# A change to a kernel

A Trainium2 kernel in Tile. Each change is traced through the code before it is run; then its result is given, and at the end why.

## The inputs

From the reference program:

~~~python
D_MODEL = 1024
BATCH = 1
SEQ = 1024
DEPTH = 2
GRID_W = 64
CTX_LEN = 256
HEAD_DIM = 64
RWKV_HEADS = 6
GQA_Q_HEADS = 6
GQA_KV_HEADS = 2
GQA_REP = GQA_Q_HEADS // GQA_KV_HEADS
NA_HEADS = 4
RWKV_W = RWKV_HEADS * HEAD_DIM
GQA_W = GQA_Q_HEADS * HEAD_DIM
GQA_KV_W = GQA_KV_HEADS * HEAD_DIM
NA_W = NA_HEADS * HEAD_DIM
D_MIX = RWKV_W + GQA_W + NA_W
DECAY_RANK = 32
ICLR_RANK = 32
RWKV_CONV_W = 3 * RWKV_W + 2 * DECAY_RANK + 2 * ICLR_RANK
RWKV_SPLIT = (RWKV_W, 2 * RWKV_W, 3 * RWKV_W, 3 * RWKV_W + 2 * DECAY_RANK)
_SPLIT_SIZES = (RWKV_CONV_W, RWKV_W, GQA_W, GQA_KV_W, GQA_KV_W, GQA_W, NA_W, NA_W, NA_W, NA_W)
D_IN = sum(_SPLIT_SIZES)
SPLIT_POINTS = tuple(int(s) for s in np.cumsum(_SPLIT_SIZES)[:-1])
Q_BLOCK = 128
NA_WIN_ROWS = 8
NA_WIN_COLS = 16
ROPE_THETA = 10000.0
DEEPNORM_ALPHA = (2 * DEPTH) ** 0.25
DEEPNORM_BETA = (8 * DEPTH) ** -0.25
LN_EPS = 1e-5
RMS_EPS = 1e-6
GN_EPS = 64e-5
kernel_name = 'hymba_style_rwkv7_gqa_natten_dit'
def setup_inputs(seed: int = 0) -> dict:
    key = jax.random.key(seed)
    ks = jax.random.split(key, 24)
    def n(k, shape):
        return jax.random.normal(k, shape, jnp.float32)
    inv_d = D_MODEL ** -0.5
    return {
        'x': n(ks[0], (BATCH, SEQ, D_MODEL)),
        'c': n(ks[1], (BATCH, D_MODEL)),
        'ctx': n(ks[2], (BATCH, CTX_LEN, D_MODEL)),
        'c_ctx': n(ks[3], (D_MODEL,)),
        'w_mod': n(ks[4], (DEPTH, D_MODEL, 3 * D_MODEL)) * (0.5 * inv_d),
        'b_mod': 0.01 * n(ks[5], (DEPTH, 3 * D_MODEL)),
        'w_in': n(ks[6], (DEPTH, D_MODEL, D_IN)) * inv_d,
        'w_out': n(ks[7], (DEPTH, D_MIX, D_MODEL)) * (DEEPNORM_BETA * D_MIX ** -0.5),
        'rwkv_conv': jnp.array([0.25, 0.5, 0.25], jnp.float32)[None, :, None]
                     + 0.05 * n(ks[8], (DEPTH, 3, RWKV_CONV_W)),
        'decay_w0': n(ks[9], (DEPTH, 2, RWKV_W)),
        'decay_w2': 0.1 * n(ks[10], (DEPTH, 2, DECAY_RANK, RWKV_W)),
        'iclr_a0': 0.5 * n(ks[11], (DEPTH, 2, RWKV_W)),
        'iclr_a2': 0.1 * n(ks[12], (DEPTH, 2, ICLR_RANK, RWKV_W)),
        'rwkv_k_k': 0.85 + 0.05 * n(ks[13], (DEPTH, RWKV_W)),
        'rwkv_k_a': 1.0 + 0.05 * n(ks[14], (DEPTH, RWKV_W)),
        'rwkv_r_k': 0.1 * n(ks[15], (DEPTH, RWKV_HEADS, HEAD_DIM)),
        'rwkv_gn_g': 1.0 + 0.05 * n(ks[16], (DEPTH, RWKV_W)),
        'rwkv_gn_b': 0.01 * n(ks[17], (DEPTH, RWKV_W)),
        'gqa_q_norm': 1.0 + 0.05 * n(ks[18], (DEPTH, HEAD_DIM)),
        'gqa_k_norm': 1.0 + 0.05 * n(ks[19], (DEPTH, HEAD_DIM)),
        'na_rpb': 0.1 * n(ks[20], (DEPTH, NA_HEADS, 2 * NA_WIN_ROWS - 1, 2 * NA_WIN_COLS - 1)),
        'ln_g': 1.0 + 0.05 * n(ks[21], (DEPTH, D_MODEL)),
        'ln_b': 0.01 * n(ks[22], (DEPTH, D_MODEL)),
    }
def setup_inputs(seed=0):
    import zlib
    import numpy as np
    out = dict(_drawn_inputs(seed))
    spreads = {}
    factors = {'ctx': 8.0,
     'c_ctx': 5.728,
     'b_mod': 8.0,
     'decay_w2': 8.0,
     'iclr_a0': 3.971,
     'iclr_a2': 4.967,
     'rwkv_k_k': 29.394,
     'rwkv_k_a': 8.0,
     'rwkv_r_k': 2.894,
     'rwkv_gn_g': 8.0,
     'rwkv_gn_b': 64.0,
     'gqa_q_norm': 8.0,
     'gqa_k_norm': 8.0,
     'na_rpb': 64.0,
     'ln_b': 3.888}
    for name, (base, spread) in spreads.items():
        noise = np.random.default_rng([zlib.crc32(name.encode()), seed]).standard_normal(out[name].shape)
        drawn = base * np.exp(spread * noise) if base else spread * noise
        out[name] = __import__('jax').numpy.asarray(drawn.astype(out[name].dtype))
    for name, factor in factors.items():
        out[name] = (out[name] * factor).astype(out[name].dtype)
    return out
~~~

## The kernel

This version passes the check below. Parts that the changes do not touch are left out, as marked.

~~~python
from contextlib import ExitStack
import numpy as np
import concourse.bass as bass
import concourse.tile as tile
from concourse import mybir
F32 = mybir.dt.float32
F32R = mybir.dt.float32r
AF = mybir.ActivationFunctionType
ALU = mybir.AluOpType
AX = mybir.AxisListType
PSUM = bass.MemoryType.PSUM
DRAM = bass.MemoryType.DRAM
D = 1024
T = 1280
TC = 256
TL = 1024
DEPTH = 2
NM = 29
KT = 8
# ... lines 20 to 27 left out
M_R, M_K, M_V, M_DA, M_RG = (0, 1, 2), (3, 4, 5), (6, 7, 8), 9, (10, 11, 12)
M_AQ, M_AK, M_AV, M_AG = (13, 14, 15), 16, 17, (18, 19, 20)
M_NQ, M_NK, M_NV, M_NG = (21, 22), (23, 24), (25, 26), (27, 28)
PC_W, PC_KK, PC_KA, PC_RK, PC_GG, PC_GB, PC_A0, PC_QN, PC_KN, PC_LG, PC_LB, NPC = (
    0, 30, 33, 36, 39, 42, 45, 51, 52, 53, 61, 69)
def grouped(t, out=False):
    return t.rearrange("p (g r c) -> p r g c" if out else "p (r g c) -> p r g c", g=8, c=8)
def body(tc, a):
    nc = tc.nc
    st = ExitStack()
    const = st.enter_context(tc.tile_pool(name="const", bufs=1))
    dram = st.enter_context(tc.tile_pool(name="dram", bufs=1, space=DRAM))
    def cload(name, shape, eng):
        t = const.tile(shape, F32, tag="c_" + name, name="c_" + name)
        eng.dma_start(out=t, in_=a[name])
        return t
    silu = cload("c_col", [128, KT, 2], nc.sync)
    ident = cload("ident", [128, 128], nc.gpsimd)
# ... lines 46 to 53 left out
    for i, e in enumerate((64 * RMS_EPS, RMS_EPS, GN_EPS, LN_EPS / ALPHA ** 2)):
        nc.vector.memset(eps[:, i:i + 1], e)
    dp = const.tile([128, DEPTH, 16], F32, tag="dp", name="dp")
    for l in range(DEPTH):
        nc.vector.tensor_scalar(out=dp[:, l, 0:3], in0=pp[:, l, PC_KA:PC_KA + 3], scalar1=0.5, scalar2=None, op0=ALU.mult)
        nc.vector.tensor_scalar(out=dp[:, l, 3:6], in0=pp[:, l, PC_KA:PC_KA + 3], scalar1=-0.5, scalar2=1.0, op0=ALU.mult, op1=ALU.add)
# ... lines 60 to 62 left out
    nc.scalar.activation(out=sg, in_=silu, func=AF.Tanh, scale=0.5)
    nc.vector.tensor_scalar(out=sg, in0=sg, scalar1=0.5, scalar2=0.5, op0=ALU.mult, op1=ALU.add)
# ... lines 65 to 70 left out
    def mod_out(pt, l, g):
        mo = mods[l][:, 8 * g:8 * g + 8, :]
        nc.vector.tensor_tensor(out=mo, in0=pt, in1=bmod[:, l, 8 * g:8 * g + 8].unsqueeze(2).to_broadcast([128, 8, 2]), op=ALU.add)
        if g == 1:
            nc.vector.tensor_scalar(out=mo, in0=mo, scalar1=1.0, scalar2=None, op0=ALU.add)
    def mod_spread(groups, pool, psum):
# ... lines 77 to 83 left out
        for i, (l, g, k) in enumerate(todo):
# ... lines 85 to 90 left out
            else:
                nc.vector.tensor_tensor(out=acc, in0=acc, in1=pm[:, 0:256], op=ALU.add)
            if i + 1 < len(todo):
                nxt = mod_load(pool, *todo[i + 1])
            yield
            if k == KT - 1:
                pt = psum.tile([128, 512], F32, tag="st", name="pt")[:, 0:16].rearrange("p (m j) -> p m j", j=2)
                for m in range(8):
                    q, c = 32 * (m // 2), 128 * (m % 2)
                    nc.tensor.matmul(out=pt[:, m, :], lhsT=acc[:, c:c + 128], rhs=ident[:, q:q + 2], start=True, stop=True)
                mod_out(pt, l, g)
                yield
# ... lines 103 to 110 stand in the diff
    vt_d = dt_("vt_d", [T, 384])
    dd_d = dt_("dd_d", [128, T])
    ls_d = dt_("ls_d", [2, 128, 4, 3, 32])
    inv_d = dt_("inv_d", [2, 128, 2, 12, 32])
    yg_d = dt_("yg_d", [8, 128, T])
    x2_d = dt_("x2_d", [128, KT, T])
    y_d = dt_("y_d", [2, T, 384])
    zs_d = dt_("zs_d", [2, 98, T], F32R)
    def open_h(l):
        s1 = ExitStack()
        hp = s1.enter_context(tc.tile_pool(name=f"h{l}", bufs=1, side="right", reuse_waits="tile"))
        hhi = hp.tile([128, KT, T], F32R, tag="hhi", name="hhi")
        hlo = hp.tile([128, KT, T], F32R, tag="hlo", name="hlo")
        return s1, hhi, hlo
    def make_h(cf, hd, b, x, tmp, eng, ks=range(KT)):
        s1, hhi, hlo = hd
        sl = slice(256 * b, 256 * b + 256)
        for k in ks:
            sc, sh = cf[k]
            nc.scalar.activation(out=hhi[:, k, sl], in_=x[:, k], func=AF.Identity, scale=sc, bias=sh)
            nc.vector.tensor_scalar(out=tmp[:, k], in0=x[:, k], scalar1=sc, scalar2=sh, op0=ALU.mult, op1=ALU.add)
        kr = slice(ks[0], ks[-1] + 1)
        eng.tensor_tensor(out=hlo[:, kr, sl], in0=tmp[:, kr], in1=hhi[:, kr, sl], op=ALU.subtract)
    def load_weights(l, wp, m, bufs):
        nk = KT // 2
        src = a["win"][l, m].rearrange("p (k c) -> p k c", k=KT)
        w = []
        for i in range(2):
            wf = wp.tile([128, nk, 128], F32, tag="wf", name="wf", bufs=2 if bufs > 3 else 1)
            nc.sync.dma_start(out=wf, in_=src[:, nk * i:nk * (i + 1)])
            wh = wp.tile([128, nk, 128], F32R, tag="wh", name="wh", bufs=bufs)
            wl = wp.tile([128, nk, 128], F32R, tag="wl", name="wl", bufs=bufs)
            nc.scalar.copy(wh, wf)
            nc.gpsimd.tensor_tensor(out=wl, in0=wf, in1=wh, op=ALU.subtract)
            w += [(wh[:, k], wl[:, k]) for k in range(nk)]
        return w
    def first_weights(l, later=False):
        sw = ExitStack()
        wp = sw.enter_context(tc.tile_pool(name=f"w{l}", bufs=2, reuse_waits="tile"))
        load = lambda: [load_weights(l, wp, m, 5) for m in (M_DA, M_K[0])]
        if later:
            return sw, wp, load
        with tc.high_priority(offset=200):
            return sw, wp, load()
    def layer_proj(l, hd, fw, lay, mid):
        last = l == DEPTH - 1
        s1, hhi, hlo = hd
        sw, wp, wfirst = fw
        wps = [wp]
        s2 = ExitStack()
        sp = s2.enter_context(tc.tile_pool(name=f"s{l}", bufs=2, reuse_waits="tile"))
        lay.update(lowrank(l, const, s2.enter_context(tc.tile_pool(name=f"aw{l}", bufs=1, reuse_waits="tile"))))
        aw = lay["aw"]
        op_ = s1.enter_context(tc.tile_pool(name=f"o{l}", bufs=2, side="right", reuse_waits="tile"))
        pj = s1.enter_context(tc.tile_pool(name=f"pj{l}", bufs=3, space=PSUM, side="right"))
        sq_ = ExitStack()
        pq = sq_.enter_context(tc.tile_pool(name=f"pq{l}", bufs=4, space=PSUM))
        def load_w(m):
            return load_weights(l, wps[-1], m, 5 if len(wps) == 1 else 3)
        def block(w, b, evac, pool=None):
            t0, n = BLK[b]
            ps = pj.tile([128, 512], F32, tag="pj", name="pj") if pool is None else pool.tile([128, 512], F32, tag="pq", name="pf")
            for k, (wh, wl) in enumerate(w):
# ... lines 174 to 181 left out
        def conv_raw():
            raw = sp.tile([128, 1283], F32, tag="raw", name="raw")
            for c in (0, 257, 1282):
                nc.gpsimd.memset(raw[:, c:c + 1], 0.0)
            def ev(b, ps):
                t0, n = GAP[b]
                nc.scalar.copy(raw[:, 1 + t0:1 + t0 + n], ps)
            return raw, ev
        def conv(m, raw, tag, blocks=(0, 1, 2)):
            o = sp.tile([128, 1281], F32, tag=tag, name=tag)
            c0, c1 = (0, 1281) if 0 in blocks else (257, 1281)
            w = [pp[:, l, PC_W + 10 * i + m:PC_W + 10 * i + m + 1] for i in range(3)]
            nc.vector.tensor_scalar(out=o[:, c0:c1], in0=raw[:, c0 + 1:c1 + 1], scalar1=w[1], scalar2=None, op0=ALU.mult)
            nc.vector.scalar_tensor_tensor(out=o[:, c0:c1], in0=raw[:, c0:c1], scalar=w[0], in1=o[:, c0:c1], op0=ALU.mult, op1=ALU.add)
            nc.vector.scalar_tensor_tensor(out=o[:, c0:c1], in0=raw[:, c0 + 2:c1 + 2], scalar=w[2], in1=o[:, c0:c1], op0=ALU.mult, op1=ALU.add)
            return o
        def conv_proj(m, tag, blocks=(0, 1, 2)):
            raw, ev = conv_raw()
            proj(m, ev, blocks)
            return conv(m, raw, tag, blocks)
        def spill(dst, src, blocks=(0, 1, 2)):
            if 0 in blocks:
                nc.sync.dma_start(out=dst[:, 0:TC], in_=src[:, 0:TC])
            nc.sync.dma_start(out=dst[:, TC:T], in_=src[:, 257:1281])
        blks = (1, 2) if last else (0, 1, 2)
        allb = (0, 1, 2)
        first = [(m, w, conv_raw()) for m, w in zip((M_DA, M_K[0]), wfirst)]
        for b in (1, 2, 0) if l else (0, 1, 2):
            for m, w, (raw, ev) in first:
                block(w, b, ev, None if m == M_DA else pq)
        o9 = conv(M_DA, first[0][2][0], "k")
# ... lines 213 to 215 left out
        for i in range(4):
            stg = sp.tile([128, T], F32, tag=("kkh", "rv")[i % 2], name="stg", bufs=1)
            for j in range(3):
                nc.sync.dma_start(out=stg[32 * j:32 * j + 32, :], in_=dd_d[32 * i:32 * i + 32, :])
            if i < 2:
                d = sp.tile([98, T], F32R, tag="v", name="zstk")
                nc.vector.memset(stg[96:98, :], 1.0)
                nc.scalar.copy(d, stg[0:98, :])
            else:
                d = sp.tile([96, T], F32R, tag=f"astk{i}", name="astk", bufs=1)
                astk.append(d)
                nc.scalar.copy(d, stg[0:96, :])
            nc.vector.tensor_tensor(out=d[64:96, :], in0=stg[64:96, :], in1=d[64:96, :], op=ALU.subtract)
            if i < 2:
                nc.gpsimd.dma_start(out=zs_d[i], in_=d)
        for c in range(3):
            k = conv_proj(M_K[c], "k") if c else conv(M_K[0], first[1][2][0], "k")
            kkh = sp.tile([128, 1281], F32, tag="kkh", name="kkh", bufs=1)
            nc.scalar.activation(out=kkh, in_=k, func=AF.Square, scale=pp[:, l, PC_KK + c:PC_KK + c + 1])
            r = conv_proj(M_R[c], "r", blks)
            spill(rw_d[0, c], r, blks)
            rv = sp.tile([128, 1281], F32, tag="rv", name="rv", bufs=1)
            nc.gpsimd.memset(rv[:, 256:257], 1.0)
            for b in allb:
# ... lines 240 to 247 left out
            nc.scalar.activation(out=kkh, in_=rv, func=AF.Copy, scale=0.5)
            bonus = []
            for b in allb:
                t0, n = GAP[b]
                u0 = BLK[b][0]
                p1 = sp.tile([128, 512], F32, tag="p1", name="p1", bufs=3)
                p2 = sp.tile([128, 512], F32, tag="p2", name="p2")
# ... lines 255 to 257 left out
                for d in range(2):
                    ps = pq.tile([128, 512], F32, tag="pq", name="psa")
                    nc.tensor.matmul(out=ps[:, :n], lhsT=aw[d][0:96, 128 * c:128 * c + 128], rhs=astk[d][:, u0:u0 + n], start=True, stop=True)
                    th = sp.tile([128, 512], F32, tag=f"th{d}", name="th")
                    nc.scalar.activation(out=th[:, :n], in_=ps[:, :n], func=AF.Tanh, scale=0.5, bias=dp[:, l, 6 + 3 * d + c:7 + 3 * d + c])
                    kd = sp.tile([128, 512], F32, tag=f"kd{d}", name="kd")
                    nc.gpsimd.tensor_tensor(out=kd[:, :n], in0=th[:, :n], in1=p2[:, :n], op=ALU.mult)
                    nc.gpsimd.tensor_tensor(out=kd[:, :n], in0=kd[:, :n], in1=p1[:, :n], op=ALU.add)
                    nc.vector.scalar_tensor_tensor(out=th[:, :n], in0=th[:, :n], scalar=1.0, in1=kkh[:, t0:t0 + n], op0=ALU.add, op1=ALU.mult)
                    nc.sync.dma_start(out=rw_d[2 + d, c, :, u0:u0 + n], in_=kd[:, :n])
                    nc.sync.dma_start(out=rw_d[4 + d, c, :, u0:u0 + n], in_=th[:, :n])
                    kds.append(kd)
                if b in blks:
                    nc.gpsimd.tensor_tensor(out=p1[:, :n], in0=kds[0][:, :n], in1=kds[1][:, :n], op=ALU.add)
                    nc.vector.scalar_tensor_tensor(out=p1[:, :n], in0=r[:, t0:t0 + n], scalar=pp[:, l, PC_RK + c:PC_RK + c + 1], in1=p1[:, :n], op0=ALU.mult, op1=ALU.mult)
                    bonus.append((b, p1))
            v = conv_proj(M_V[c], "v")
            for g in range(3):
                tts = range(4 * g, min(4 * g + 4, 10))
                pt = pq.tile([128, 4, 128], F32, tag="pq", name="pt")
                for j, tt in enumerate(tts):
                    c0 = 128 * tt + (1 if tt >= 2 else 0)
                    nc.tensor.transpose(pt[:, j, :], v[:, c0:c0 + 128], ident)
                vt = sp.tile([128, 4, 128], F32, tag="vt", name="vt")
                n = len(tts)
                nc.scalar.copy(vt[:, :n, :], pt[:, :n, :])
                nc.sync.dma_start(out=vt_d[512 * g:512 * g + 128 * n, 128 * c:128 * c + 128].rearrange("(j p) c -> p j c", p=128),
                                  in_=vt[:, :n, :])
            for b, p1 in bonus:
                t0, n = GAP[b]
                u0 = BLK[b][0]
                p2 = sp.tile([128, 512], F32, tag="p2", name="p2")
# ... lines 290 to 293 left out
        s2.close()
        s3 = ExitStack()
        sp = s3.enter_context(tc.tile_pool(name=f"t{l}", bufs=2, reuse_waits="tile"))
        rope = []
        def qk_proj(m, gcol, e, sc, dst, blocks):
            raw = sp.tile([128, T], F32, tag="qr", name="qr")
            sq = sp.tile([128, T], F32, tag="sq", name="sq")
            lo = 0 if 0 in blocks else TC
            def ev(b, ps):
                t0, n = BLK[b]
                nc.scalar.activation(out=sq[:, t0:t0 + n], in_=ps, func=AF.Square)
                nc.scalar.activation(out=raw[:, t0:t0 + n], in_=ps, func=AF.Copy, scale=gcol)
            proj(m, ev, blocks)
            for b in blocks:
# ... lines 308 to 310 left out
                nc.scalar.activation(out=sq[:, t0:t0 + n], in_=ps[:, :n], func=AF.Sqrt, scale=sc, bias=eps[:, e:e + 1])
            nc.vector.reciprocal(sq[:, lo:], sq[:, lo:])
            nc.vector.tensor_tensor(out=raw[:, lo:], in0=raw[:, lo:], in1=sq[:, lo:], op=ALU.mult)
            if not rope:
                for nm in ("cos", "sin"):
                    rope.append(sp.tile([128, TL], F32, tag=nm, name=nm, bufs=1))
                    nc.sync.dma_start(out=rope[-1], in_=a[nm])
            cos, sin = rope
            rot = sp.tile([128, TL], F32, tag="rot", name="rot")
            for q in range(4):
                nc.sync.dma_start(out=rot[32 * q:32 * q + 32, :], in_=raw[32 * (q ^ 1):32 * (q ^ 1) + 32, TC:T])
# ... lines 322 to 328 stand in the diff
                nc.sync.dma_start(out=dst[:, TC:].rearrange("p (g t) -> p g t", g=8)[:, :, 64 * b - 64:64 * b], in_=o.rearrange("p (g t) -> p g t", g=8))
            else:
                nc.sync.dma_start(out=dst[:, t0:t0 + n], in_=o[:, :n])
        def n_proj(m, scale, dst, blocks):
# ... lines 333 to 340 stand in the diff
                t0, n = BLK[b]
                o = op_.tile([128, 512], F32, tag="o", name="o")
                nc.scalar.activation(out=o[:, :n], in_=ps, func=AF.Tanh, scale=0.5)
                nc.vector.scalar_tensor_tensor(out=o[:, :n], in0=o[:, :n], scalar=1.0, in1=ps, op0=ALU.add, op1=ALU.mult)
# ... lines 345 to 353 stand in the diff
        wvl = sp.tile([128, KT, 384], F32R, tag="wvl", name="wvl", bufs=1)
        for g in range(KT):
            wf = wps[-1].tile([128, 384], F32, tag="wf", name="wf", bufs=2)
            nc.sync.dma_start(out=wf, in_=a["wv"][l, :, g])
            nc.scalar.copy(wvh[:, g], wf)
            nc.gpsimd.tensor_tensor(out=wvl[:, g], in0=wf, in1=wvh[:, g], op=ALU.subtract)
        for i in (1, 2):
            qk_proj(M_AQ[i], pp[:, l, PC_QN:PC_QN + 1], 0, 1.0, pair(q_d, i), blks)
        for tt in range(10):
            tsl = slice(128 * tt, 128 * tt + 128)
            ps = pj.tile([128, 384], F32, tag="pj", name="pv")
            for k in range(KT):
                nc.tensor.matmul(out=ps, lhsT=hhi[:, k, tsl], rhs=wvh[:, k], start=(k == 0), stop=False)
                nc.tensor.matmul(out=ps, lhsT=hhi[:, k, tsl], rhs=wvl[:, k], start=False, stop=False)
                nc.tensor.matmul(out=ps, lhsT=hlo[:, k, tsl], rhs=wvh[:, k], start=False, stop=(k == KT - 1))
            o = op_.tile([128, 384], F32, tag="o", name="ov")
            nc.scalar.copy(o, ps)
            nc.sync.dma_start(out=vg_d[tt], in_=o[:, 0:128])
            if tt < 2:
                nc.sync.dma_start(out=vn_d[tt], in_=o[:, 128:384])
# ... lines 374 to 392 stand in the diff
        with ExitStack() as es:
            wq = es.enter_context(tc.tile_pool(name="wm", bufs=3, reuse_waits="tile"))
            xp = es.enter_context(tc.tile_pool(name="xs", bufs=3, reuse_waits="tile"))
            es.enter_context(tc.tile_pool(name="pn", bufs=4, space=PSUM))
            pm = es.enter_context(tc.tile_pool(name="pm", bufs=1, space=PSUM))
            silu32 = xp.tile([128, KT, 32], F32, tag="silu32", name="silu32", bufs=1)
            nc.gpsimd.memset(silu32, 0.0)
            nc.vector.tensor_copy(silu32[:, :, 0:2], silu)
            sel = xp.tile([128, 2], F32, tag="sel", name="sel", bufs=1)
            nc.vector.tensor_reduce(out=sel, in_=ident.rearrange("p (q j) -> p j q", j=32)[:, 0:2, :], op=ALU.add, axis=AX.X)
            mo = mods[0][:, 0:16, :].rearrange("p (g m) j -> p g m j", g=2)
            bm = bmod[:, 0, 0:16].rearrange("p (g m) -> p g m", g=2)
            for m in range(KT):
                wt = wq.tile([128, KT, 256], F32, tag="wt", name="wt")
                nc.sync.dma_start(out=wt, in_=a["wm0"][m])
                x = xp.tile([128, T], F32, tag="x", name="x")
# ... lines 409 to 416 left out
                nc.scalar.copy(rows, ps[:, 0:256])
# ... lines 418 to 420 left out
                nc.vector.tensor_tensor(out=mo[:, :, m], in0=pt, in1=bm[:, :, m].unsqueeze(2).to_broadcast([128, 2, 2]), op=ALU.add)
                nc.vector.tensor_scalar(out=mo[:, 1, m], in0=mo[:, 1, m], scalar1=1.0, scalar2=None, op0=ALU.add)
                tmp = xp.tile([128, T], F32, tag="xm", name="xm", bufs=2)
                s1, hhi, hlo = hd
                for sl, j in ((slice(0, TC), 1), (slice(TC, T), 0)):
                    sc, sh = mo[:, 1, m, j:j + 1], mo[:, 0, m, j:j + 1]
                    nc.scalar.activation(out=hhi[:, m, sl], in_=x[:, sl], func=AF.Identity, scale=sc, bias=sh)
                    nc.vector.tensor_scalar(out=tmp[:, sl], in0=x[:, sl], scalar1=sc, scalar2=sh, op0=ALU.mult, op1=ALU.add)
                (nc.vector, nc.gpsimd)[m % 2].tensor_tensor(out=hlo[:, m], in0=tmp, in1=hhi[:, m], op=ALU.subtract)
        return sw, wp, w
    def lowrank(l, pool, apool):
        zw = [pool.tile([98, 384], F32R, tag=f"zw{d}", name=f"zw{d}") for d in range(2)]
        aw = [apool.tile([96, 384], F32R, tag=f"aw{d}", name=f"aw{d}") for d in range(2)]
        with tc.tile_pool(name=f"lr{l}", bufs=2) as lp:
            for dst, src, w0 in ((zw, "w2", 1), (aw, "a2", 0)):
                for d in range(2):
                    s = lp.tile([98, 384], F32, tag="s", name="s")
                    for j in range(3):
                        nc.sync.dma_start(out=s[32 * j:32 * j + 32, :], in_=a[src][l, d])
                    nc.vector.tensor_copy(dst[d][0:96, :], s[0:96, :])
                    nc.vector.tensor_tensor(out=dst[d][32:64, :], in0=s[32:64, :], in1=dst[d][32:64, :], op=ALU.subtract)
                    if w0:
                        for j in range(2):
                            nc.sync.dma_start(out=s[96 + j:97 + j, :], in_=a["w0"][l, d:d + 1])
                        nc.vector.tensor_copy(dst[d][96:98, :], s[96:98, :])
                        nc.vector.tensor_tensor(out=dst[d][96:98, :], in0=s[96:98, :], in1=dst[d][96:98, :], op=ALU.subtract)
                        nc.vector.tensor_copy(dst[d][96:97, :], s[96:97, :])
        return dict(zw=zw, aw=aw)
    QSA = ((32 * 3, 32 * 1), (32 * 2, 32 * 0))
    QV = ((32 * 2, 32 * 0), (32 * 3, 32 * 1))
    NW = T // 128
    def wave_block(w, d):
        if d == 0:
            return w
        return 1 - w if w < 2 else 11 - w
    def rwkv(l, lay):
        last = l == DEPTH - 1
        es = ExitStack()
        rp = es.enter_context(tc.tile_pool(name=f"rw{l}", bufs=1, reuse_waits="tile"))
        r2 = es.enter_context(tc.tile_pool(name=f"rx{l}", bufs=1, reuse_waits="tile"))
        r3 = es.enter_context(tc.tile_pool(name=f"ry{l}", bufs=1, reuse_waits="tile"))
        pb = es.enter_context(tc.tile_pool(name=f"pb{l}", bufs=1, space=PSUM))
        pa = es.enter_context(tc.tile_pool(name=f"pa{l}", bufs=2, space=PSUM))
        bank = pb.tile([128, 512], F32, tag="ch", name="ch")
        rs = sa = bank[:, 0:192].rearrange("p (c v) -> p c v", c=3)
        z = bank[:, 0:384].rearrange("p (d c v) -> p d c v", d=2, c=3)
        zw = lay["zw"]
        tri = rp.tile([128, 2, 128], F32, tag="tri", name="tri")
        nc.sync.dma_start(out=tri, in_=a["tri"])
        msk = rp.tile([128, 2, 64], F32, tag="msk", name="msk")
# ... lines 471 to 475 left out
        for g in S:
            for p in range(2):
                o = slice(64 * p, 64 * p + 64)
                nc.vector.tensor_copy(g[o, :, :, p, :], ident[o, 64 * p:64 * p + 64].unsqueeze(1).unsqueeze(1).to_broadcast([64, 4, 3, 64]))
# ... lines 480 to 486 left out
        def wave_pre(w):
            dc = r2.tile([128, 2, 4, 3], F32, tag="dc", name="dc", bufs=4)
            prep[w] = dict(dc=dc, d=[], g=[])
            for d in range(2):
# ... lines 491 to 504 left out
                nc.scalar.activation(out=th, in_=ps, func=AF.Tanh, scale=0.5)
                nc.vector.tensor_scalar(out=th, in0=th, scalar1=1.0, scalar2=None, op0=ALU.add)
# ... lines 507 to 513 left out
                nc.scalar.activation(out=lp[:, :, :, o:o + 32], in_=cu, func=AF.Exp, scale=-0.5 * EM05)
                nc.scalar.activation(out=iv, in_=cu, func=AF.Exp, scale=0.5 * EM05)
                nc.scalar.copy(dc[:, d], lp[:, :, :, 32 * o:32 * o + 1].rearrange("p c j o -> p (j o) c"))
# ... lines 517 to 528 left out
                prep[w]["g"].append(g)
                prep[w]["d"].append((kb, 64 if need_r else 32))
# ... lines 531 to 541 left out
        def wave_gram(w):
            for d in range(2):
                g, kb = prep[w]["g"][d], prep[w]["d"][d][0]
                nr = prep[w]["d"][d][1]
                for h in range(2):
# ... lines 547 to 551 left out
                    for i in range(2):
                        rs_ = slice(64 * i, 64 * i + 64)
                        for p in range(2):
                            nc.vector.tensor_tensor(out=g[64 - 64 * p:128 - 64 * p, 2 * h + i, :, p, :nr], in0=gt[rs_, :, p, :nr],
                                                    in1=msk[rs_, d, :nr].unsqueeze(1).to_broadcast([64, 3, nr]), op=ALU.mult)
# ... lines 557 to 598 left out
        def wave_merge(w):
# ... lines 600 to 602 left out
            for x_, lhs in enumerate((None, po)):
# ... lines 604 to 613 left out
                else:
                    nc.vector.tensor_tensor(out=tt, in0=mg, in1=di[:, 1], op=ALU.subtract)
            prep[w]["tt"] = tt
        def wave_chain(w):
# ... lines 618 to 622 left out
            for j in range(4):
# ... lines 624 to 640 left out
                nc.scalar.copy(rsb, rs)
# ... lines 642 to 650 left out
                for d in range(2):
                    for p in range(2):
                        q = QSA[d][p]
                        eng = nc.scalar.copy if (d, p) != (1, 1) else nc.vector.tensor_copy
                        eng(x[q:q + 32, d, :, p, :], sa[q:q + 32])
# ... lines 656 to 664 left out
                if yst is not None:
                    pend.append(lambda j=j, x=x, jc=jc: out_step(w, j, x, jc, gs, yst))
# ... lines 667 to 669 left out
        def out_step(w, j, x, jc, gs, yst):
# ... lines 671 to 677 left out
            nc.scalar.copy(yst[:, j], y)
# ... lines 679 to 686 left out
        def out_block(b, odd):
# ... lines 688 to 697 left out
            nc.sync.dma_start(out=gt, in_=gate_d[0:3, :, ts_].rearrange("c p t -> p c t"))
            nc.gpsimd.tensor_tensor(out=y, in0=y, in1=yb, op=ALU.add)
            sm = r3.tile([128, 2, 6], F32, tag="sm", name="sm")
            nc.vector.tensor_reduce(out=sm[:, 0], in_=y, op=ALU.add, axis=AX.X)
            nc.vector.tensor_scalar(out=sm[:, 0], in0=sm[:, 0], scalar1=-1.0 / 64, scalar2=None, op0=ALU.mult)
            nc.vector.tensor_tensor(out=y, in0=y, in1=sm[:, 0].unsqueeze(2).to_broadcast([128, 6, 64]), op=ALU.add)
            nc.scalar.activation(out=yb, in_=y, func=AF.Square)
            nc.vector.tensor_reduce(out=sm[:, 1], in_=yb, op=ALU.add, axis=AX.X)
            nc.vector.tensor_scalar(out=sm[:, 1], in0=sm[:, 1], scalar1=1.0 / 64, scalar2=GN_EPS, op0=ALU.mult, op1=ALU.add)
            nc.gpsimd.tensor_tensor(out=sm[:, 1], in0=sm[:, 1], in1=nhalf[:, 0:1].to_broadcast([128, 6]), op=ALU.pow)
            nc.vector.tensor_tensor(out=yb.rearrange("p (c e) v -> p e c v", e=2), in0=y.rearrange("p (e c) v -> p e c v", e=2),
                                    in1=sm[:, 1].rearrange("p (e c) -> p e c", e=2).unsqueeze(3).to_broadcast([128, 2, 3, 64]), op=ALU.mult)
            ps = pa.tile([128, 3, 128], F32, tag="pp", name="pso")
            for c in range(3):
                nc.tensor.transpose(ps[:, c], hv(yb)[:, 128 * c:128 * c + 128], ident)
            for c in range(3):
                nc.scalar.activation(out=y.rearrange("p (c e) v -> p c (e v)", e=2)[:, c], in_=ps[:, c], func=AF.Identity,
                                     scale=pp[:, l, PC_GG + c:PC_GG + c + 1], bias=pp[:, l, PC_GB + c:PC_GB + c + 1])
            ybc = y.rearrange("p (c e) v -> p c (e v)", e=2)
            nc.gpsimd.tensor_tensor(out=ybc, in0=ybc, in1=bv, op=ALU.add)
            nc.vector.tensor_tensor(out=ybc, in0=ybc, in1=gt, op=ALU.mult)
            nc.sync.dma_start(out=yg_d[0:3, :, ts_].rearrange("c p t -> p c t"), in_=ybc)
        stages = dict(p=wave_pre, g=wave_gram, l=wave_low, i=wave_inv, k=wave_kt, m=wave_merge)
        for w in range(-3, NW):
            if w >= 0:
                wave_chain(w)
            for c in "ikpglm":
                v = w + (2 if c in "ikm" else 3)
                if 0 <= v < NW:
                    stages[c](v)
            for i, b in enumerate((11 - w, w) if w > 5 else (0, 1) if w == 1 and not last else ()):
                out_block(b, i)
        for f in pend:
            f()
        es.close()
    def follow(ins, prev):
        tc.add_manual_dep(ins.ins, prev.ins.name, mybir.DependencyInfo(mybir.DependencyClass.NoSync, mybir.DependencyReason.DATA), reason="order")
    def attention(l):
        last = l == DEPTH - 1
        lo = TC if last else 0
        es = ExitStack()
        kw = dict(side="right", reuse_waits="tile")
        ap1 = es.enter_context(tc.tile_pool(name=f"at{l}", bufs=1, **kw))
        ap2 = es.enter_context(tc.tile_pool(name=f"au{l}", bufs=2, **kw))
        pst = es.enter_context(tc.tile_pool(name=f"pst{l}", bufs=2, space=PSUM, side="right"))
        py = es.enter_context(tc.tile_pool(name=f"py{l}", bufs=1, space=PSUM, side="right"))
        wn = es.enter_context(tc.tile_pool(name=f"wn{l}", bufs=1, **kw))
# ... lines 745 to 773 stand in the diff
            nc.sync.dma_start(out=v, in_=src[:, :, col:col + 64].rearrange("j p c -> p j c"))
            return v
        def pair_max(q, k, jobs, nq, bias):
            nm = ap2.tile([128, 8], F32, tag="nm", name="nm")
            for i, job in enumerate(jobs):
                q0 = job["q0"]
                for qt in range(nq // 128):
                    qc = q0 + 128 * qt
                    pcs = job["parts"](qt)
                    mx = ap2.tile([128, 4], F32, tag="mx", name="mx", bufs=4)
                    for n_, (c0, o, bcol) in enumerate(pcs):
                        sp_ = pst.tile([128, 512], F32, tag="sm", name="sm", bufs=2)
                        nc.tensor.matmul(out=sp_[:, :o], lhsT=q[0][:, qc:qc + 128], rhs=k[0][:, c0:c0 + o], start=True, stop=True)
                        if bcol is None:
                            nc.vector.tensor_reduce(out=mx[:, n_:n_ + 1], in_=sp_[:, :o], op=ALU.max, axis=AX.X)
                        else:
                            nc.vector.tensor_tensor_reduce(out=sp_[:, :o], in0=sp_[:, :o], in1=bias[0][:, bcol:bcol + o], scale=1.0, scalar=-3.0e38,
                                                           op0=ALU.add, op1=ALU.max, accum_out=mx[:, n_:n_ + 1])
# ... lines 792 to 794 left out
            for i, job in enumerate(jobs):
                q0 = job["q0"]
                mt = pst.tile([128, 512], F32, tag="sm", name="mt", bufs=2)
                for qt in range(nq // 128):
                    nc.tensor.matmul(out=mt[64:65, 128 * qt:128 * qt + 128], lhsT=nm[:, 4 * i + qt:4 * i + qt + 1], rhs=ident, start=True, stop=True, tile_position=(0, 64))
                nc.scalar.copy(q[1][64:65, q0:q0 + nq], mt[64:65, :nq])
                yield
        def pair_main(q, k, v, jobs, nq, och, bias, end):
            gt = ap2.tile([128, 512], F32, tag="gt", name="gtl")
            ct, cr = divmod(och, 128)
            for i, q0 in enumerate(j["q0"] for j in jobs):
                dst, src = gt[64 * i:64 * i + 64, :nq], gate_d[ct, cr:cr + 64]
                if bias is None:
                    nc.sync.dma_start(out=dst, in_=src[:, q0:q0 + nq])
                else:
                    nc.sync.dma_start(out=dst.rearrange("p (r c) -> p r c", c=32), in_=src[:, TC:].rearrange("p (r c) -> p r c", c=64)[:, :, 32 * i:32 * i + 32])
            y = py.tile([128, 512], F32, tag="y", name="y")
            acc = [ap2.tile([128, 512], F32, tag=f"acc{i}", name=f"acc{i}", bufs=1) for i in range(2)]
            sums = [None, None]
            todo, after = [], []
            def split(c0, c1):
                return [(h, max(c0, 512 * h), min(c1, 512 * h + 512)) for h in range(2) if c0 < 512 * h + 512 and c1 > 512 * h]
            def weigh(stop=False):
                lanes = [[], []]
                for x_ in range(max(len(u[3]) for u in todo)):
                    for i, first, pt, tiles in todo:
                        t, cc, _ = tiles[x_]
                        if cc is None:
                            src = [(i, 0, nq, nq * x_)]
                        else:
                            src = [(h, lo - 512 * h, hi - 512 * h, lo - cc[0]) for h, lo, hi in split(*cc)]
                        for h, c0, c1, p0 in src:
                            for a0 in range(c0, c1, 256):
                                a1 = min(a0 + 256, c1)
                                lanes[h].append((t, pt, a0, a1, p0 + a0 - c0, first and not lanes[h]))
                order = []
                for n_ in range(max(len(z) for z in lanes)):
                    order += [(i, n_) + z[n_] for i, z in enumerate(lanes) if n_ < len(z)]
                for n_, (i, at, t, pt, a0, a1, p0, start) in enumerate(order):
# ... lines 834 to 839 left out
            for g in range(len(jobs[0]["steps"])):
                new = []
                for i, job in enumerate(jobs):
# ... lines 843 to 851 left out
                    pt = ap2.tile([128, 512], F32, tag=f"pt{i}", name=f"pt{i}", bufs=3)
                    eng = nc.vector if i or end else nc.gpsimd
# ... lines 854 to 856 left out
                    else:
                        nc.vector.tensor_tensor(out=pt[:, :w], in0=sp_[:, :w], in1=bias[1][:, b:b + w], op=ALU.add)
# ... lines 859 to 861 left out
                    elif b is None:
                        eng.tensor_tensor(out=acc[i][:, :w], in0=sums[i][:, :w], in1=pt[:, :w], op=ALU.add)
                        sums[i] = acc[i]
                    else:
                        for h, lo, hi in split(*cc):
                            part_ = acc[h][:, lo - 512 * h:hi - 512 * h]
                            eng.tensor_tensor(out=part_, in0=part_, in1=pt[:, lo - cc[0]:hi - cc[0]], op=ALU.add)
                    new.append((i, g == 0, pt, tiles))
                    after.append(mm)
# ... lines 871 to 901 left out
            def spread():
# ... lines 903 to 912 left out
                for i, q0 in enumerate(j["q0"] for j in jobs):
                    dst, src = yg_d[ct, cr:cr + 64], gt[64 * i:64 * i + 64, :nq]
# ... lines 915 to 1002 left out
    def out_weights(l, es, est):
        w1 = es.enter_context(tc.tile_pool(name=f"ow{l}", bufs=1, reuse_waits="tile"))
        w0 = est.enter_context(tc.tile_pool(name=f"of{l}", bufs=4, reuse_waits="tile"))
        wh, wl = [], []
        for m in range(8):
            wf = w0.tile([128, KT, 128], F32, tag="wf", name="wf")
            nc.sync.dma_start(out=wf, in_=a["wout"][l, m].rearrange("p (k c) -> p k c", k=KT))
            wh.append(w1.tile([128, KT, 128], F32R, tag=f"wh{m}", name="wh"))
            wl.append(w1.tile([128, KT, 128], F32R, tag=f"wl{m}", name="wl"))
# ... lines 1012 to 1014 left out
    def out_proj(l, so, ow, x_src, x_dst, hd):
# ... lines 1016 to 1018 left out
        w3 = so.enter_context(tc.tile_pool(name=f"oy{l}", bufs=2, reuse_waits="tile"))
        pj = [so.enter_context(tc.tile_pool(name=f"oj{l}", bufs=3, space=PSUM))]
        n = 256
        NY = 10
        def fetch(b, ys, ks):
            t0 = 256 * b
            for k in ks:
                yf = w3.tile([128, n], F32, tag="yf", name="yf", bufs=2)
                nc.sync.dma_start(out=yf, in_=yg_d[k, :, t0:t0 + n])
                yh = w3.tile([128, n], F32R, tag="yh", name="yh", bufs=NY)
                yl = w3.tile([128, n], F32R, tag="yl", name="yl", bufs=NY)
                nc.scalar.copy(yh, yf)
                nc.gpsimd.tensor_tensor(out=yl, in0=yf, in1=yh, op=ALU.subtract)
                ys.append((yh, yl))
        w2 = es.enter_context(tc.tile_pool(name=f"ox{l}", bufs=2, side="right", reuse_waits="tile"))
# ... lines 1034 to 1037 left out
        pj.append(es.enter_context(tc.tile_pool(name=f"ok{l}", bufs=4, space=PSUM, side="right")))
        pl = es.enter_context(tc.tile_pool(name=f"ol{l}", bufs=1, space=PSUM, side="right"))
# ... lines 1040 to 1057 left out
        def add(b, i, ps, s):
# ... lines 1059 to 1068 left out
        def norm(b, s):
# ... lines 1070 to 1079 left out
            nc.scalar.activation(out=mb, in_=pm[:, 0], func=AF.Copy, scale=-1.0 / D)
            nc.vector.tensor_tensor(out=s, in0=s, in1=mb.unsqueeze(1).to_broadcast([128, KT, n]), op=ALU.add)
# ... lines 1082 to 1085 left out
            nc.scalar.activation(out=mb, in_=pm[:, 1], func=AF.Sqrt, scale=1.0 / D, bias=eps[:, 3:4])
            nc.vector.reciprocal(mb, mb)
            for h_ in range(2):
                ks = slice(4 * h_, 4 * h_ + 4)
                nc.vector.tensor_tensor(out=s[:, ks], in0=s[:, ks], in1=mb.unsqueeze(1).to_broadcast([128, 4, n]), op=ALU.mult)
            if not last:
                j = 1 if b == 0 else 0
                make_h([(gb[:, 0, k, j:j + 1], gb[:, 1, k, j:j + 1]) for k in range(KT)], hd, b, s, sq, nc.vector)
            for m in range(8):
                nc.gpsimd.tensor_scalar(out=s[:, m], in0=s[:, m], scalar1=pp[:, l, PC_LG + m:PC_LG + m + 1], scalar2=pp[:, l, PC_LB + m:PC_LB + m + 1], op0=ALU.mult, op1=ALU.add)
# ... lines 1096 to 1098 left out
        def norm_last(b, s):
# ... lines 1100 to 1109 left out
            nc.scalar.activation(out=mb, in_=pm[:, 0], func=AF.Copy, scale=-1.0 / D)
            parts = [range(k, k + 2) for k in range(0, KT, 2)]
            for ks in parts:
                v = s[:, ks[0]:ks[-1] + 1]
                nc.vector.tensor_tensor(out=v, in0=v, in1=mb.unsqueeze(1).to_broadcast([128, 2, n]), op=ALU.add)
# ... lines 1115 to 1117 left out
            nc.scalar.activation(out=mb, in_=pm[:, 1], func=AF.Sqrt, scale=1.0 / D, bias=eps[:, 3:4])
# ... lines 1119 to 1121 left out
            for ks in parts:
                kr = slice(ks[0], ks[-1] + 1)
                nc.vector.tensor_tensor(out=s[:, kr], in0=s[:, kr], in1=mb.unsqueeze(1).to_broadcast([128, 2, n]), op=ALU.mult)
                if not last:
                    make_h([(gb[:, 0, k, j:j + 1], gb[:, 1, k, j:j + 1]) for k in range(KT)], hd, b, s, sq, nc.vector, ks)
                for m in ks:
                    g_, b_ = pp[:, l, PC_LG + m:PC_LG + m + 1], pp[:, l, PC_LB + m:PC_LB + m + 1]
                    if last and m % 2 == 0:
                        nc.scalar.activation(out=s[:, m], in_=s[:, m], func=AF.Identity, scale=g_, bias=b_)
                    else:
                        nc.gpsimd.tensor_scalar(out=s[:, m], in0=s[:, m], scalar1=g_, scalar2=b_, op0=ALU.mult, op1=ALU.add)
# ... lines 1133 to 1138 left out
        for x_, b in enumerate(order):
# ... lines 1140 to 1143 left out
            for k, ps in enumerate(half(0, ys)):
                if k == 3:
                    next(nm, None)
            add(b, 0, ps, s)
            if nxt is not None:
                fetch(nxt, yn, kord[0:NY - KT])
            for k, ps in enumerate(half(1, ys)):
# ... lines 1151 to 1155 left out
                elif k == 3 and nxt is not None:
                    fetch(nxt, yn, kord[NY - KT:NY - KT + 2])
                elif k == 5 and nxt is not None:
                    fetch(nxt, yn, kord[NY - KT + 2:NY - KT + 4])
                elif k == 7 and nxt is not None:
                    fetch(nxt, yn, kord[NY - KT + 4:KT])
            add(b, 1, ps, s)
# ... lines 1163 to 1166 left out
        so.close()
        fw = None if last else first_weights(l + 1)
        for _ in nm:
            pass
        es.close()
        return fw
    hd = open_h(0)
    fw = h_first(hd)
    with tc.tile_pool(name="zt", bufs=1) as ztp:
        zt = ztp.tile([128, 384], F32, tag="zt", name="zt")
        nc.gpsimd.memset(zt, 0.0)
        for i in range(4):
            nc.gpsimd.dma_start(out=inv_d[i // 2, :, i % 2].rearrange("p c t -> p (c t)"), in_=zt)
    for l in range(DEPTH):
        lay = {}
        layer_proj(l, hd, fw, lay, lambda: rwkv(l, lay))
        attention(l)
        so = ExitStack()
        with ExitStack() as es:
            ow = out_weights(l, so, es)
        hd = None if l == DEPTH - 1 else open_h(l + 1)
        fw = out_proj(l, so, ow, a["xT"] if l == 0 else x2_d, x2_d if l == 0 else a["out"], hd)
    st.close()
def arrays(inp):
    f = np.ascontiguousarray
    x, ctx = np.asarray(inp["x"])[0], np.asarray(inp["ctx"])[0]
    o = {}
    xa = np.concatenate([ctx, x], 0).T
    o["xT"] = f(xa.reshape(KT, 128, T).transpose(1, 0, 2))
    cc = np.stack([np.asarray(inp["c"])[0], np.asarray(inp["c_ctx"])], 1)
# ... lines 1197 to 1210 left out
    ang = np.concatenate([ar, ac, ar, ac], -1).T
# ... lines 1212 to 1219 left out
    dup = lambda z: np.concatenate([np.asarray(z)] * 2, -1)
    o["pp"] = f(np.concatenate(
        [cols(cv[:, i]) for i in range(3)]
        + [cols(inp[n]) for n in ("rwkv_k_k", "rwkv_k_a", "rwkv_r_k", "rwkv_gn_g", "rwkv_gn_b", "iclr_a0")]
        + [cols(dup(np.asarray(inp[n])[:, perm[:64]])) for n in ("gqa_q_norm", "gqa_k_norm")] + [ cols(inp["ln_g"]), cols(inp["ln_b"])], -1))
    o["ident"] = np.eye(128, dtype=np.float32)
# ... lines 1226 to 1230 left out
    fw = np.concatenate([ii < t, ii <= t], 1)
    bw = np.concatenate([ii > t, ii >= t], 1)
    o["msk"] = f(np.stack([np.tile(fw, (4, 1)), np.tile(bw, (4, 1))], 1).astype(np.float32))
# ... lines 1234 to 1243 left out
    def table(q0, nq, k0, nk, q_first):
# ... lines 1245 to 1248 left out
        return pad[:, :, ix if q_first else ix.T]
# ... lines 1250 to 1253 left out
def kernel(**inputs):
# ... lines 1255 to 1264 left out
    return np.ascontiguousarray(o.transpose(1, 0, 2).reshape(D, TL).T)[None]
~~~

## The check

Each version is built for the chip and then run in the instruction-level simulator with its race detector on. The run must end, and the outputs must be finite and agree with the reference within bounds. A version can fail by a data race, a semaphore race, a deadlock, NaN or inf, wrong values, a read of memory that it has not written, or a refusal by the build. The simulator fills memory that was never written with NaN and refuses most reads of bytes that still belong to an earlier tile. Tile gives a tile its slot at its first write; tiles of one tag take their slots in the order in which the code first writes them, while other ready work may be reordered; a deadlock over slots is found when the kernel is built.

## Change 1, to the kernel above

~~~diff
--- before.py
+++ after.py
@@ -103,8 +103,8 @@
     def dt_(name, shape, dt=F32):
         return dram.tile(shape, dt, tag=name, name=name)
     gate_d = dt_("gate_d", [8, 128, T])
-    q_d = dt_("q_d", [10, 64, T])
-    k_d = dt_("k_d", [6, 64, T])
+    q_d = dt_("q_d", [2, 10, 64, T])
+    k_d = dt_("k_d", [2, 6, 64, T])
     vg_d = dt_("vg_d", [10, 128, 128])
     vn_d = dt_("vn_d", [10, 128, 256])
     rw_d = dt_("rw_d", [7, 3, 128, T])
@@ -322,7 +322,12 @@
             nc.gpsimd.tensor_tensor(out=rot, in0=rot, in1=sin, op=ALU.mult)
             nc.gpsimd.tensor_tensor(out=raw[:, TC:], in0=raw[:, TC:], in1=cos, op=ALU.mult)
             nc.vector.tensor_tensor(out=raw[:, TC:], in0=raw[:, TC:], in1=rot, op=ALU.add)
-            nc.sync.dma_start(out=dst[:, lo:], in_=raw[:, lo:])
+            hi = sp.tile([128, T], F32R, tag="hi", name="hi")
+            lw = sp.tile([128, T], F32R, tag="lw", name="lw")
+            nc.scalar.copy(hi[:, lo:], raw[:, lo:])
+            nc.gpsimd.tensor_tensor(out=lw[:, lo:], in0=raw[:, lo:], in1=hi[:, lo:], op=ALU.subtract)
+            for d, z in zip(dst, (hi, lw)):
+                nc.sync.dma_start(out=d[:, lo:], in_=z.bitcast(F32)[:, lo:])
         def store(dst, b, o):
             t0, n = BLK[b]
             if b:
@@ -333,8 +338,14 @@
             def ev(b, ps):
                 t0, n = BLK[b]
                 o = op_.tile([128, 512], F32, tag="o", name="o")
-                nc.scalar.activation(out=grouped(o, True) if b else o[:, :n], in_=grouped(ps) if b else ps, func=AF.Copy, scale=scale)
-                store(dst, b, o)
+                hi = sp.tile([128, 512], F32R, tag="hi", name="hi")
+                lw = sp.tile([128, 512], F32R, tag="lw", name="lw")
+                view = (lambda z: grouped(z, True)) if b else (lambda z: z[:, :n])
+                nc.scalar.activation(out=view(o), in_=grouped(ps) if b else ps, func=AF.Copy, scale=scale)
+                nc.scalar.copy(hi[:, :n], o[:, :n])
+                nc.gpsimd.tensor_tensor(out=lw[:, :n], in0=o[:, :n], in1=hi[:, :n], op=ALU.subtract)
+                for d, z in zip(dst, (hi, lw)):
+                    store(d, b, z.bitcast(F32))
             proj(m, ev, blocks)
         def g_proj(m, dst, blocks):
             def ev(b, ps):
@@ -345,9 +356,7 @@
                 nc.sync.dma_start(out=dst[:, t0:t0 + n], in_=o[:, :n])
             proj(m, ev, blocks)
         def pair(dst, i):
-            return dst[2 * i:2 * i + 2].rearrange("h d t -> (h d) t")
-        for i, m in list(enumerate(M_RG))[:2]:
-            g_proj(m, gate_d[i], blks)
+            return [dst[j, 2 * i:2 * i + 2].rearrange("h d t -> (h d) t") for j in range(2)]
         qk_proj(M_AK, pp[:, l, PC_KN:PC_KN + 1], 1, 1.0 / 64, pair(k_d, 0), allb)
         qk_proj(M_AQ[0], pp[:, l, PC_QN:PC_QN + 1], 0, 1.0, pair(q_d, 0), blks)
         wvh = sp.tile([128, KT, 384], F32R, tag="wvh", name="wvh", bufs=1)
@@ -374,19 +383,17 @@
             else:
                 for j in range(2):
                     nc.sync.dma_start(out=vn_d[2:10].rearrange("g (r c) v -> r g c v", c=8)[2 * tt - 4 + j], in_=o[64 * j:64 * j + 64, 128:384])
-        for i, m in list(enumerate(M_RG))[2:]:
-            g_proj(m, gate_d[i], blks)
+        for i, m in enumerate(M_NK):
+            n_proj(m, 1.0, pair(k_d, 1 + i), allb)
+        for i, m in enumerate(M_NQ):
+            n_proj(m, 0.125, pair(q_d, 3 + i), blks)
         s3.close()
         sw.close()
         sq_.close()
         mid()
         wps.append(s1.enter_context(tc.tile_pool(name=f"v{l}", bufs=2, side="right", reuse_waits="tile")))
-        for i, m in enumerate(M_NK):
-            n_proj(m, 1.0, pair(k_d, 1 + i), allb)
-        for i, m in enumerate(M_NQ):
-            n_proj(m, 0.125, pair(q_d, 3 + i), blks)
-        for i, m in list(enumerate(M_AG + M_NG))[::-1]:
-            g_proj(m, gate_d[3 + i], blks)
+        for i, m in list(enumerate(M_RG + M_AG + M_NG))[::-1]:
+            g_proj(m, gate_d[i], blks)
         s1.close()
     def h_first(hd):
         sw, wp, load = first_weights(0, later=True)
@@ -745,29 +752,25 @@
         ms = mod_spread(((1, 2),) if last else ((0, 2), (1, 1), (1, 0)), wn, pst)
         onec = ap1.tile([128, 32], F32, tag="onec", name="onec")
         nc.vector.memset(onec, 1.0)
-        nl = [0]
-        def dup(src, c0=0):
+        k2s = [ap1.tile([65, T], F32R, tag=f"k2{i}", name=f"k2{i}") for i in range(2)]
+        for z in k2s:
+            nc.vector.tensor_scalar(out=z[64:65, :], in0=ident[64:65, 0:64].unsqueeze(2).to_broadcast([1, 64, 20]), scalar1=0.0, scalar2=1.0, op0=ALU.mult, op1=ALU.add)
+        nl = [0, 0]
+        def fetch(dsts, c0=0):
             nl[0] += 1
-            sg_ = ap2.tile([128, T], F32, tag="k1", name="stg") if nl[0] == 2 else ap2.tile([128, T], F32, tag="stg", name="stg", bufs=1)
             eng = nc.scalar if nl[0] <= 2 else nc.sync
-            for i in range(2):
-                eng.dma_start(out=sg_[64 * i:64 * i + 64, c0:], in_=src[:, c0:])
-            return sg_
+            for d, src in dsts:
+                eng.dma_start(out=d.bitcast(F32)[:, c0:], in_=src[:, c0:])
         def load_k(h):
-            sg_ = dup(k_d[h])
             k1 = ap2.tile([128, T], F32R, tag="k1", name="k1")
-            k2 = ap2.tile([65, T], F32R, tag="k2", name="k2")
-            nc.scalar.copy(k1, sg_)
-            nc.gpsimd.tensor_tensor(out=k2[0:64, :], in0=sg_[0:64, :], in1=k1[0:64, :], op=ALU.subtract)
-            nc.vector.tensor_scalar(out=k2[64:65, :], in0=sg_[64:65, :], scalar1=0.0, scalar2=1.0, op0=ALU.mult, op1=ALU.add)
+            k2 = k2s[nl[1] % 2]
+            nl[1] += 1
+            fetch([(k1[0:64], k_d[0, h]), (k1[64:128], k_d[0, h]), (k2[0:64], k_d[1, h])])
             return k1, k2
         def load_q(h):
-            sg_ = dup(q_d[h], lo)
             q1 = ap2.tile([128, T], F32R, tag="q1", name="q1")
             q2 = ap2.tile([65, T], F32R, tag="q2", name="q2")
-            nc.scalar.copy(q1[:, lo:], sg_[:, lo:])
-            nc.scalar.copy(q2[0:64, lo:], q1[0:64, lo:])
-            nc.gpsimd.tensor_tensor(out=q1[64:128, lo:], in0=sg_[64:128, lo:], in1=q1[64:128, lo:], op=ALU.subtract)
+            fetch([(q1[0:64], q_d[0, h]), (q1[64:128], q_d[1, h]), (q2[0:64], q_d[0, h])], lo)
             return q1, q2
         def load_v(src, col):
             v = ap2.tile([128, 10, 64], F32, tag="v", name="v")
~~~

### Trace

1. The diff, in its order.
   - `q_d`, `k_d` gain a leading dimension of 2, for a rounded half and a remainder.
   - `qk_proj` adds F32R tiles `hi` and `lw` of [128, T], tags "hi"/"lw" in pool `t{l}`, and stores each through `bitcast(F32)`.
   - `n_proj` adds `hi`/`lw` of [128, 512] under the same tags and two `store` calls.
   - `pair` returns two views.
   - The `g_proj` loops over `M_RG` leave their two places before `mid()`. The `M_NK`/`M_NQ` projections move ahead of `s3.close()`. One loop over `M_RG + M_AG + M_NG`, reversed, now stands after `mid()` and writes `gate_d[0..7]`.
   - `attention` drops `dup`, makes two lasting `k2s` tiles in `ap1`, and loads q and k halves directly by DMA.

2. Indices of the enlarged DRAM tensors. `dst[j, 2 * i:2 * i + 2]` gives [2, 64, T], flattened to [128, T]. For k, i is 0, 1, 2 and covers heads 0 to 5. For q, i is 0, 1, 2 and then 3, 4, covering heads 0 to 9. All are in bounds. `load_k` reads `k_d[0, h]` and `k_d[1, h]`; `load_q` reads `q_d[0, h]` and `q_d[1, h]`. Each is written under that name in the same layer before attention. In layer 1 the q blocks are (1, 2) and `lo` is 256, so columns 256 onward are written and the fetch starts at 256.

3. `qk_proj` operands. `nc.scalar.copy(hi[:, lo:], raw[:, lo:])` is SBUF to SBUF on ScalarE. The GpSimd subtract reads `raw` and `hi`, both SBUF. The sync DMA moves F32 to F32 after the bitcast. The Trainium skill's DMA page ties a casting DMA to the GpSimd queue and says a float32r destination always casts, so the F32 view on both sides keeps these copies plain. `lo` is 0 or 256, as for the old store.

4. `n_proj` shapes. For b = 0, n = 256 and `view(o)` is `o[:, :256]`; `hi[:, :256]` and `lw[:, :256]` are filled and `store` sends `o[:, :n]`. For b = 1 and 2, `grouped(o, True)` permutes all 512 columns, `hi`/`lw` copy all 512 in that order, and `store` sends the whole tile as 8 groups of 64. Does anything read an unfilled column? At b = 0 the `else` branch of `store` slices to 256, and at b = 1, 2 all 512 exist.

5. Is `sp` alive when `n_proj` runs? It was rebound to pool `t{l}`, and the calls now stand before `s3.close()`. `len(wps)` is 1 there, so `load_weights` gets 5 buffers, the same tag shape the pool already serves. PSUM still comes from `pj`.

6. Space during `t{l}`. `qr`, `sq`: 2 x 5120 each, 20480. `cos`, `sin`: 8192. `rot`: 8192. `wvh`, `wvl`: 24576. `hi`, `lw`: 20480. Sum 81920. `hhi`, `hlo`: 81920. Weights: 4096 + 10240 + 10240 = 24576. `o`: 4096. Total 192512 bytes, against about 212992 usable. The constants are partly left out, so the sum cannot be completed, yet about 20 KB remains for small tables. In attention, `k2s` adds 10240 while the old `k2` (10240) and `stg` (5120) leave, so that side shrinks.

7. The ones row. `k2s` row 64 is filled once from `ident[64:65, 0:64]` broadcast to 64 x 20 = 1280 elements, times 0 plus 1. `ident` is finite, so the row is 1.0. Later fetches write rows 0 to 63 only, so the row survives. The output is 2-D and the input 3-D with equal counts; whether the builder minds the rank is not shown.

8. `k2s` alternates by `nl[1] % 2` without a new tile per head. Could a third load be written in code before the first head's last reader? With lasting tiles the program order alone would then pick the data. The order of loads against `pair_main` lies in left-out lines 915 to 1002, so this stays undecided and carries no weight.

9. q and k products. `q1` rows 0 to 63 hold q's rounded half, rows 64 to 127 its remainder; `k1` holds k's rounded half twice; `q2` pairs q's rounded half with k's remainder, and row 64 still gets the negated maximum from `pair_max`. These are the former sums.

10. The moved gates. Who reads `gate_d[0]` to `gate_d[2]`, and when? In `out_block`: `nc.sync.dma_start(out=gt, in_=gate_d[0:3, :, ts_].rearrange("c p t -> p c t"))`. `out_block` is called from the wave loop of `rwkv`: `(11 - w, w) if w > 5 else (0, 1) if w == 1 and not last`. And `layer_proj(l, hd, fw, lay, lambda: rwkv(l, lay))` makes `rwkv` the `mid` argument.

11. Run layer 0 by hand. Before the change, `g_proj(m, gate_d[i], blks)` for i = 0, 1 came ahead of `qk_proj`, and i = 2 ahead of `s3.close()`, so all three were written before `mid()`. Now nothing printed before `mid()` writes `gate_d`. At w = 1 `out_block(0, 0)` and `out_block(1, 1)` read the first gate columns; at w = 6 blocks 5 and 6 follow, and at w = 9 blocks 2 and 9. The writer loop runs only after `mid()` returns, i from 7 down to 0, so `gate_d[0]` comes last.

12. Can dependency tracking turn this round? Tile orders accesses of the same bytes in the order the code issues them. A read issued first, followed by a write of the same bytes, becomes a write-after-read edge: the `g_proj` stores wait for the `out_block` reads. That fixes the wrong order rather than curing it. In layer 0 no earlier layer filled `gate_d`, and the zero fill before the loop touches only `inv_d`.

13. The effect. `gt` takes bytes of a DRAM tile whose first access is a read. `nc.vector.tensor_tensor(out=ybc, in0=ybc, in1=gt, op=ALU.mult)` then multiplies the RWKV output by it and the product goes to `yg_d[0:3]`, read by `out_proj`. In layer 1 the same read would take layer 0's gates, stale, but layer 0 is met first.

14. Forecast. The rank question and the `k2s` order are only possible faults on lines not shown. The gate read is certain on every schedule: `rwkv` reads `gate_d[0:3]` in layer 0 before any write. It should show as a read of never-written memory; the NaN fill reaching the output is the same fault seen later.

Verdict before the run: it reads memory that it has not written, or goes out of bounds (chance of passing: 3 in 100).

### Result

The version produced NaN or inf.

~~~text
NonfiniteError: gate_d_92 has 49152 nan elements, 100%
~~~

## Trying a fix

Steps 10 to 13 found it: the 49152 elements named for `gate_d_92` equal 3 x 128 x 128, one `out_block` load of `gate_d[0:3]`, all NaN. A repair must put the `M_RG` stores before `mid()`, while `s3` and `sw` are open; only attention's gates may follow it.

~~~diff
--- before.py
+++ after.py
@@ -388,4 +388,6 @@
         for i, m in enumerate(M_NQ):
             n_proj(m, 0.125, pair(q_d, 3 + i), blks)
+        for i, m in enumerate(M_RG):
+            g_proj(m, gate_d[i], blks)
         s3.close()
         sw.close()
@@ -393,6 +395,6 @@
         mid()
         wps.append(s1.enter_context(tc.tile_pool(name=f"v{l}", bufs=2, side="right", reuse_waits="tile")))
-        for i, m in list(enumerate(M_RG + M_AG + M_NG))[::-1]:
-            g_proj(m, gate_d[i], blks)
+        for i, m in list(enumerate(M_AG + M_NG))[::-1]:
+            g_proj(m, gate_d[3 + i], blks)
         s1.close()
     def h_first(hd):
~~~

The three RWKV gates are now stored before `rwkv` issues its loads, so each load follows its writer; blocks (1, 2) in layer 1 still cover every column that `out_block` reads there. The patch adds no tile tag, and `g_proj` uses pools still open at that point. The remaining risk is the alternating `k2s` pair: a load placed in left-out code ahead of an older reader would give wrong values. That is judged unlikely. Chance of passing: 85 in 100.

The patched version passed the check.

The pass confirms that writing gates 0 to 2 before `mid()` removes the NaN, and that the earlier neighborhood projections stand in the simulator; the patched version was not run on a chip. It cures the fault and gives up only the place of the `M_RG` projections after `mid()`. "A repair must put the `M_RG` stores before `mid()`" is too strict: by the order rule alone they could also stand inside `rwkv` ahead of the first `out_block`, with a weight pool open there. Nor is `s3` needed, since `g_proj` takes `o` from `op_` and weights from `wps`. The block's width rests on left-out `ts_`.

## Why change 1 failed

The deciding rule is that, for accesses of the same bytes, program order is dependency order: Tile keeps a traced load ahead of a store of those bytes traced later, so the late store only waits for the read. It comes from the code's order and Tile's tracking; the message shows only the NaN.

The kernel before the change had the same load in `out_block`. It was protected by its two `M_RG` loops ahead of `mid()`.

A chip would be harmed too, by the code's own order: layer 0 would multiply by leftover DRAM bytes, and layer 1 by layer 0's gates (not run).

The trace in hindsight. Steps 10 and 11 decided it, and both hold. Step 14 expected a "read of never-written memory"; the message shows that same read as NaN in `gate_d`.

Recounted: step 6's 192512 bytes hold, as do w = 6 giving blocks 5 and 6 and w = 9 giving 2 and 9.

Step 7's rank doubt is settled, since the failing version was built and run. Step 8's doubt about `k2s` rested on left-out lines; the patched version keeps those tiles and passed, which settles it for the simulator alone. Step 6's constants were partly left out, but the build found room for them. Step 13's stale layer 1 gates were not run.

To carry over. When a change moves a projection across a callback such as `mid()`, list every DRAM tile that the callback reads and check, in every layer, that the write of that layer's values is traced first; Tile keeps the traced order of a load and a store of the same bytes and cannot put the later store ahead of the earlier load.
